# A change to a kernel

A Trainium2 kernel in raw Bass. Each change is traced through the code before it is run; then its result is given, and at the end why.

## The inputs

From the reference program:

~~~python
D_MODEL = 1024
BATCH = 1
SEQ = 512
DEPTH = 2
N_EVEN = (DEPTH + 1) // 2
N_ODD = DEPTH // 2
ALPHA = (2 * DEPTH) ** 0.25
BETA = (8 * DEPTH) ** -0.25
LN_EPS = 1e-5
MLSTM_HEADS = 4
RET_HEADS = 4
HEAD_DIM = D_MODEL // 8
MLSTM_W = MLSTM_HEADS * HEAD_DIM
RET_W = RET_HEADS * HEAD_DIM
CHUNK = 128
CONV_WIDTH = 4
IN0_SPLITS = (MLSTM_W, 2 * MLSTM_W, 3 * MLSTM_W, 4 * MLSTM_W,
              4 * MLSTM_W + MLSTM_HEADS, 4 * MLSTM_W + 2 * MLSTM_HEADS,
              4 * MLSTM_W + 2 * MLSTM_HEADS + RET_W,
              4 * MLSTM_W + 2 * MLSTM_HEADS + 2 * RET_W,
              4 * MLSTM_W + 2 * MLSTM_HEADS + 3 * RET_W)
IN0_COLS = 4 * MLSTM_W + 2 * MLSTM_HEADS + 4 * RET_W
DIL_HEADS = 8
DIL_DH = D_MODEL // 16
DIL_W = DIL_HEADS * DIL_DH
DIL_CONFIGS = ((128, 1), (512, 4), (2048, 16))
IN1_COLS = len(DIL_CONFIGS) * 3 * DIL_W
N_EXPERTS = 32
N_GROUPS = 4
EXPERTS_PER_GROUP = N_EXPERTS // N_GROUPS
TOP_K = 2
D_EXPERT = D_MODEL // 4
MOE_BLOCK = 128
def setup_inputs(seed: int = 0) -> dict:
    key = jax.random.key(seed)
    ks = jax.random.split(key, 18)
    f32 = jnp.float32
    def nrm(k, shape, scale):
        return jax.random.normal(k, shape, f32) * scale
    return {
        "x": nrm(ks[0], (BATCH, SEQ, D_MODEL), 1.0),
        "w_in_even": nrm(ks[1], (N_EVEN, D_MODEL, IN0_COLS), D_MODEL ** -0.5),
        "i_bias": nrm(ks[2], (N_EVEN, MLSTM_HEADS), 0.1),
        "f_bias": jnp.linspace(3.0, 6.0, MLSTM_HEADS)[None] + nrm(ks[3], (N_EVEN, MLSTM_HEADS), 0.1),
        "conv_w": nrm(ks[4], (N_EVEN, CONV_WIDTH, 2 * MLSTM_W), CONV_WIDTH ** -0.5),
        "conv_b": nrm(ks[5], (N_EVEN, 2 * MLSTM_W), 0.02),
        "mlstm_norm_g": 1.0 + nrm(ks[6], (N_EVEN, MLSTM_W), 0.02),
        "ret_norm_g": 1.0 + nrm(ks[7], (N_EVEN, RET_W), 0.02),
        "w_out_even": nrm(ks[8], (N_EVEN, MLSTM_W + RET_W, D_MODEL), (MLSTM_W + RET_W) ** -0.5 * BETA),
        "w_in_odd": nrm(ks[9], (N_ODD, D_MODEL, IN1_COLS), D_MODEL ** -0.5),
        "w_out_odd": nrm(ks[10], (N_ODD, DIL_W, D_MODEL), DIL_W ** -0.5 * BETA),
        "router_w": nrm(ks[11], (D_MODEL, N_EXPERTS), D_MODEL ** -0.5),
        "router_bias": nrm(ks[12], (N_EXPERTS,), 0.01),
        "w_gate": nrm(ks[13], (DEPTH, N_EXPERTS, D_MODEL, D_EXPERT), D_MODEL ** -0.5),
        "w_up": nrm(ks[14], (DEPTH, N_EXPERTS, D_MODEL, D_EXPERT), D_MODEL ** -0.5),
        "w_down": nrm(ks[15], (DEPTH, N_EXPERTS, D_EXPERT, D_MODEL), D_EXPERT ** -0.5 * BETA),
        "ln_g": 1.0 + nrm(ks[16], (DEPTH, 2, D_MODEL), 0.02),
        "ln_b": nrm(ks[17], (DEPTH, 2, D_MODEL), 0.02),
    }
def setup_inputs(seed=0):
    import zlib
    import numpy as np
    out = dict(_drawn_inputs(seed))
    spreads = {}
    factors = {'i_bias': 200.0, 'conv_b': 3.12, 'ret_norm_g': 3.468}
    for name, (base, spread) in spreads.items():
        noise = np.random.default_rng([zlib.crc32(name.encode()), seed]).standard_normal(out[name].shape)
        drawn = base * np.exp(spread * noise) if base else spread * noise
        out[name] = __import__('jax').numpy.asarray(drawn.astype(out[name].dtype))
    for name, factor in factors.items():
        out[name] = (out[name] * factor).astype(out[name].dtype)
    return out
~~~

## The kernel

This version passes the check below. Parts that the changes do not touch are left out, as marked.

~~~python
import concourse.bass as bass
from concourse import mybir
from contextlib import ExitStack, contextmanager
class Count:
    def __init__(self, eng, name="count"):
        self.eng, self.reg = eng, eng.alloc_register(name)
    def wait(self, sem, value, met):
        self.eng.reg_mov(self.reg, value)
        value = self.eng.snap(self.reg)
        self.eng.wait_ge(met, 1)
        self.eng.wait_ge(sem, value)
class Order:
# ... lines 13 to 15 left out
    def __call__(self, ins, plain=False):
# ... lines 17 to 24 left out
    def rolled(self, i, per_iter, iters):
# ... lines 26 to 29 left out
        self.loop, self.n = None, start + per_iter * iters
def trunk(nc, x, w_in_even, i_bias, f_bias, conv_w, conv_b, mlstm_norm_g, ret_norm_g, w_out_even,
# ... lines 32 to 36 left out
    P = 128
    T, D = x.shape[1], x.shape[2]
    NT, KT = T // P, D // P
# ... lines 40 to 46 left out
    NFIX = 9
    TRIP = 6
    NCOL = NFIX + 3 * TRIP + 3
# ... lines 50 to 64 left out
    with ctx:
        KB = 1024
        BASE = 20 * KB
        class Zone:
            def __init__(self, start, size):
                self.at, self.end = start, start + size
            def take(self, name, shape, dt):
                n = 1
                for s in shape[1:]:
                    n *= s
                n *= 2 if dt == bf16 else 4
                t = nc.alloc_sbuf_tensor_at(name, shape, dt, offset=self.at)
                self.at += (n + 31) // 32 * 32
                assert self.at <= self.end, name
                return t
        spare = Zone(4 * KB, 12 * KB)
        lnab = spare.take("lnab", [P, 2, D], f32)
        xs = spare.take("xs", [P, D], f32)
        router_z = Zone(12 * KB, 4 * KB)
# ... lines 84 to 86 left out
        low = Zone(BASE - 4 * KB, KB)
# ... lines 88 to 93 left out
        const = Zone(BASE, 18 * KB)
# ... lines 95 to 98 left out
        before = const.take("before", [P, P], bf16)
# ... lines 100 to 112 left out
        rwg1 = Zone(const.at + KB, KB).take("rwg1", [P, KT, E], f32)
        router_z = Zone(const.at, KB)
# ... lines 115 to 118 left out
        cwr = Zone(const.at, 4 * KB).take("cwr", [5, D], f32)
        lngb_z = Zone(const.at, 8 * KB)
# ... lines 121 to 123 left out
        lngb_z = Zone(const.at, 8 * KB)
        sc = [[lngb_z.take(f"sc{i}{b}", [P, T], f32) for b in range(2)] for i in range(2)]
        lngb_z = Zone(const.at, 8 * KB)
        dd1 = lngb_z.take("dd1", [P, 1280], f32)
        mbd = lngb_z.take("mbd", [P, NT, P], f32)
        wdx = Zone(const.at, 8 * KB).take("wdx", [P, 2, D], f32)
# ... lines 130 to 137 left out
        h = Zone(BASE + 18 * KB, 16 * KB).take("h", [P, NT, D], f32)
        wgx = Zone(BASE + 18 * KB, 16 * KB).take("wgx", [P, 2, KT, F], f32)
        z = Zone(BASE + 18 * KB, 16 * KB)
        pt = [z.take(f"pt{i}", [P, 1280], f32) for i in range(2)]
        dd = [z.take("dd0", [P, 1280], f32), dd1]
        XZ = BASE + 34 * KB
        z = Zone(XZ, 32 * KB)
        xt_hi = z.take("xt_hi", [P, KT, T], f32r)
        xt_lo = z.take("xt_lo", [P, KT, T], f32r)
        R = BASE + 66 * KB
        z = Zone(R, 48 * KB)
        raw = [z.take(f"raw{i}", [P, 4, C], f32) for i in range(2)]
        wh = [z.take(f"wh{i}", [P, 4, C], f32r) for i in range(2)]
        wl = [z.take(f"wl{i}", [P, 4, C], f32r) for i in range(2)]
        z = Zone(R + 48 * KB, 90 * KB)
        zy = Zone(z.at, 32 * KB)
        ymt_hi = zy.take("ymt_hi", [P, NH, T], f32r)
        ymt_lo = zy.take("ymt_lo", [P, NH, T], f32r)
        yrt_hi = zy.take("yrt_hi", [P, NH, T], f32r)
        yrt_lo = zy.take("yrt_lo", [P, NH, T], f32r)
        qk = z.take("qk", [P, 2, 2, NH, T], f32)
        v = z.take("v", [P, 2, NT, NH, VW], f32)
        pads = Zone(z.at, 8 * KB)
        wif_hl = pads.take("wif_hl", [P, KT, P], f32r)
        glo = pads.take("glo", [64, T], f32)
        og = z.take("og", [P, 2, NT, NH * HD], f32)
        mb = z.take("mb", [P, NH, T], f32)
        rows = z.take("rows", [64, T], f32)
        mrow = z.take("mrow", [4, T], f32)
        zf = z.take("zf", [4, T], f32)
        ex = z.take("ex", [4, T], f32)
        gn = z.take("gn", [P, 2, NH * HD], f32)
        hm = z.take("hm", [P, NT, HD], f32)
        mvr = z.take("mvr", [P, 4 * NT, 2], f32)
        z = Zone(R + 48 * KB, 90 * KB)
        yo_hi, yo_lo = (Zone(z.at + i * 8 * KB, 8 * KB).take(s, [P, NT, T], f32r)
# ... lines 174 to 186 stand in the diff
        place1 = tail_z.take("place1", [P, T], f32)
        twice = tail_z.take("twice", [P, T], f32)
        pz = Zone(z.at, 16 * KB)
        near_t = pz.take("near_t", [P, 448], f32)
        jdiff = pz.take("jdiff", [P, 224], i32)
        quarter = pz.take("quarter", [P, 224], i32)
        rest = pz.take("rest", [P, 224], f32)
        jfloat = pz.take("jfloat", [P, 224], f32)
        pts[0] = [z.take(f"pts0{b}", [P, NT * T], f32) for b in range(2)]
        v3 = z.take("v3", [P, 3, NT, 8 * DH], f32)
        near1 = z.take("near1", [P, 2, 224], f32)
        wgu, wd = [], []
        for i, at in enumerate((34, 82, 130)):
            z = Zone(BASE + at * KB, 48 * KB)
            wgu.append(z.take(f"wgu{i}", [P, 2, 2, KT, F], f32))
            wd.append(z.take(f"wd{i}", [P, 2, 2, D], f32))
        z = Zone(BASE + 130 * KB, 32 * KB)
        y2 = [z.take(f"y2{i}", [P, 2 * D], f32) for i in range(NT)]
        A = BASE + 178 * KB
        ht = Zone(A, 16 * KB).take("ht", [P, KT, T], f32)
        z = Zone(A, 16 * KB)
        xg = [z.take(f"xg{i}", [P, D], f32) for i in range(3)]
        xgt = z.take("xgt", [P, KT, P], f32)
        z = Zone(A + 16 * KB, 8 * KB)
        yt = [z.take(f"yt{i}", [P, D], f32) for i in range(2)]
        cmp = Zone(A + 16 * KB, 3 * KB).take("cmp", [1, NOVER, E], f32)
        z = Zone(A + 16 * KB, 8 * KB)
        sel = z.take("sel", [P, NT, E], f32)
        msel = z.take("msel", [P, NT, E], f32)
        m8g = z.take("m8g", [P, NT, 4, 8], f32)
        t1 = z.take("t1", [P, 2, NT, E], f32)
        pos = z.take("pos", [P, NT, E], f32)
# ... lines 219 to 232 left out
        z = Zone(A + 24 * KB, 2 * KB)
# ... lines 234 to 249 left out
        z = Zone(20480 - 3 * KB, 3 * KB)
# ... lines 251 to 253 left out
        z = Zone(20480 - 3 * KB, 3 * KB)
# ... lines 255 to 258 left out
        z = Zone(20480 - 3 * KB, 3 * KB)
# ... lines 260 to 262 left out
        bank = [ctx.enter_context(nc.psum_tensor(f"bank{i}", [P, 512], f32)) for i in range(8)]
# ... lines 264 to 279 left out
        READ, NEG_ABS, ROWS, UC = 1, 2, 3, 4
# ... lines 281 to 286 left out
        w_hi, w_lo = sem("w_hi_ready"), sem("w_lo_ready")
# ... lines 288 to 322 left out
        (xg_tr, xgt_a, xgt_d, gu_done, sg_ready, hh_ready, ht_tr, ht_sb, dn_done, ya_ready,
# ... lines 324 to 337 left out
        U_WOUT, U_ODD, U_WOUT2 = 16, 20, 38
# ... lines 339 to 342 left out
        def raw_of(u, slot):
            return early[slot] if u in (U_ODD, U_ODD + 1) else raw[slot]
# ... lines 345 to 356 left out
        def loads_of(u):
            c = (u - U_ODD) // 2
# ... lines 359 to 366 left out
        def _(sp):
# ... lines 368 to 373 left out
            def load_unit(u, slot, w, row0, col):
                sp.wait_ge(w_lo, u + 1)
                sp.dma_start(raw[slot][:, :, :], unit_src(w, row0, col)).then_inc(raw_in[slot], 16)
            def load_ln(n):
                if n == 1 or n == 3:
                    sp.wait_ge(dn_done[n // 2], 4)
# ... lines 380 to 407 left out
            def refill(l, s, experts, q, at=0):
                sp.wait_ge(gu_half[l], q - 2)
                load_gate_up(l, s, experts, at, (0,))
                sp.wait_ge(gu_done[l], q - 2)
                load_gate_up(l, s, experts, at, (1,))
            def load_pair(l, s, experts, q=None):
                if q is not None:
                    refill(l, s, experts, q)
                else:
                    load_gate_up(l, s, experts)
                if q is not None:
                    sp.wait_ge(dn_done[l], q - 2)
                load_down(l, s, experts)
            def odd_unit(m):
                (g, o), dst = ODD[m // 2], raw_of(U_ODD + m, m % 2)
                w = xo.rearrange("(p k) c -> p k c", k=KT)[:, 4 * (m % 2):4 * (m % 2) + 4, :]
                if o is None:
                    sp.dma_start(dst[:, :, :], w[:, :, 2 * C:3 * C]).then_inc(raw_in[m % 2], 16)
                    return
                src = w.rearrange("p k (g s o c) -> p k g s o c", g=3, s=3, o=2)
                for i in range(2):
                    part = src[:, :, i + 1, 2, o, :] if g is None else src[:, :, g, i, o, :]
                    sp.dma_start(dst[:, :, 256 * i:256 * (i + 1)], part).then_inc(raw_in[m % 2], 16)
            def expert_weights(l):
                refill(l, 0, (7,), 3, at=1)
                for q in range(4, NFIX):
                    refill(l, q % 3, (2 * q, 2 * q + 1), q)
                sp.wait_ge(blk_ready, l + 1)
                iters = sp.value_load(ni[0:1, 0:1], min_val=1, max_val=3)
                with sp.Fori(0, iters) as it:
                    for j in range(TRIP):
                        e = [sp.value_load(be[0:1, ds(2 * TRIP * it + (2 * j + b), 1)], min_val=0, max_val=E - 1)
                             for b in range(2)]
# ... lines 441 to 450 stand in the diff
                for t in range(NT):
                    sp.dma_start(y2[t][:, :], y_rows[l][2 * t * P:2 * (t + 1) * P, :]
                                 .rearrange("(p c) d -> p (c d)", c=2)).then_inc(y2_in[t], 16)
                load_ln(2 * l + 1)
            def zero_rows(n):
                l, at = n // 4, 2 * P * (n % 4)
                if n == 0:
                    sp.wait_ge(consts, 1)
                sp.dma_start(y_rows[l][at:at + 2 * P, :].rearrange("(p c) d -> p c d", c=2),
                             lnab[:, 0:1, :].to_broadcast([P, 2, D])).then_inc(y_zero, 16)
            for u in range(1, 2 * 8):
                load_unit(u, u % 2, xe, u % 2 * 4 * P, slice(CHUNK_COL[u // 2], CHUNK_COL[u // 2] + C))
                if 4 <= u < 12:
                    zero_rows(u - 4)
            sp.wait_ge(y_zero, 8 * 16)
            load_ln(0)
            for u in range(4):
                half, c = u // 2, u % 2
                if u == 3:
                    sp.wait_ge(o_ready, 8)
                    for t in range(NT):
                        sp.dma_start(h[:, t, :], x[0, t * P:(t + 1) * P, :]).then_inc(x_in[t], 16)
                load_unit(U_WOUT + u, c, woe, half * 4 * P, slice(c * C, (c + 1) * C))
            sp.wait_ge(unit_done, U_WOUT + 2)
            load_gate_up(0, 0, (0, 1))
            sp.wait_ge(xt_ps, KT + 2 * NH)
            load_gate_up(0, 2, (5,), at=1)
            load_down(0, 2, (4, 5))
            sp.wait_ge(unit_done, U_WOUT + 2 + 2)
            load_down(0, 1, (2, 3))
            sp.wait_ge(w_lo, U_ODD + 2)
            load_down(0, 0, (0, 1))
            sp.wait_ge(tile_out, NT)
            load_gate_up(0, 1, (2, 3), parts=(0,))
            sp.wait_ge(unit_done, U_ODD + 2)
            load_gate_up(0, 1, (2, 3), parts=(1,))
            sp.wait_ge(rows_out, 16 * NT)
            load_gate_up(0, 2, (4,))
            sp.wait_ge(xg_in[0][0], 16)
# ... lines 490 to 495 stand in the diff
                odd_unit(m)
                if m == 8:
                    load_ln(2)
            for c in range(2):
                load_unit(U_WOUT2 + c, c, woo, 0, slice(c * C, (c + 1) * C))
            sp.wait_ge(unit_done, U_WOUT2 + 2)
            load_gate_up(1, 0, (0, 1))
            sp.wait_ge(w_lo, U_WOUT2 + 2 + 2)
            load_down(1, 0, (0, 1))
            sp.wait_ge(yl, 4)
            load_pair(1, 2, (4, 5))
            sp.wait_ge(tile_out, 2 * NT)
            load_gate_up(1, 1, (2, 3), parts=(1,))
            sp.wait_ge(unit_done, U_WOUT2 + 2 + 2)
            load_gate_up(1, 1, (2, 3), parts=(0,))
            sp.wait_ge(rows_out, 2 * 16 * NT)
            load_down(1, 1, (2, 3))
            sp.wait_ge(xg_in[1][0], 16)
            load_extra(1)
            expert_weights(1)
            load_y(1)
            for t in range(NT):
                wait_ln(sp, t)
                sp.dma_start(out[0, t * P:(t + 1) * P, :], h[:, t, :]).then_inc(out_stored, 16)
            sp.wait_ge(out_stored, 16 * NT)
        @block.gpsimd
        def _(pool):
            link = Order(pool, pool_o)
            column_reg = pool.alloc_register("column")
            def column(value):
                pool.reg_mov(column_reg, value)
                return pool.snap(column_reg, min_val=0, max_val=NCOL - 1)
# ... lines 528 to 584 left out
            def dispatch(l):
# ... lines 586 to 604 left out
                for q in range(NFIX):
# ... lines 606 to 612 left out
                iters = pool.value_load(ni[0:1, 0:1], min_val=1, max_val=3)
                with pool.Fori(0, iters) as it, moved.rolled(it, 2 * TRIP, 0):
                    for j in range(TRIP):
                        q, s, par = TRIP * it + (NFIX + j), (NFIX + j) % 3, (NFIX + j) % 2
# ... lines 617 to 621 left out
                        link.count.wait(y_out[l][par], (TRIP // 2 * 16) * it + 16 * ((NFIX + j) // 2), consts)
# ... lines 623 to 626 left out
                for s in range(3):
                    link.count.wait(xg_in[l][s], (TRIP // 3 * 16) * iters + 16 * ((NFIX + 5 - s) // 3), consts)
                col = column(TRIP * iters + NFIX)
                pool.tensor_copy(last_to[:, :], td[:, ds(col, 1)]).then_inc(last_in, 1)
                link.count.wait(dn_done[l], TRIP * iters + NFIX, consts)
                pool.iota(twice[:, :], pattern=[[2, T]], base=0, channel_multiplier=0, **exact).then_inc(last_in, 1)
                for par in range(2):
                    link.count.wait(y_out[l][par], (TRIP // 2 * 16) * iters + 16 * ((NFIX + 1 - par) // 2), consts)
# ... lines 635 to 643 left out
        def _(act):
# ... lines 645 to 649 left out
            def split_unit(u, slot):
                act.wait_ge(raw_in[slot], 16 * loads_of(u))
                act.wait_ge(unit_done, u + 1)
                act.activation(wh[slot][:, :, :], raw_of(u, slot)[:, :, :], ACT.Copy).then_inc(w_hi, 1)
# ... lines 654 to 785 left out
            def experts(l):
# ... lines 787 to 796 left out
                def pair(q, par, first):
                    act.wait_ge(gu_done[l], q + 1)
                    if not first:
                        act.wait_ge(hh_ready[l], q)
                    act.activation(sg[:, :], bank[2][:, 0:F], ACT.Silu).then_inc(sg_ready[l], 1)
                    act.wait_ge(ht_tr[l], q + 1)
                    if not first:
                        act.wait_ge(dn_done[l], q)
                    act.activation(htt[:, :, :], bank[4][:, 0:2 * P].rearrange("p (k t) -> p k t", t=P),
                                   ACT.Copy).then_inc(ht_sb[l], 1)
                    keep_rows(q + 1)
                    act.wait_ge(dn_done[l], q + 1)
                def keep_y(par):
                    act.activation(yt[par][:, 0:512], bank[5][:, :], ACT.Copy).then_inc(ya_ready[l], 1)
                act.wait_ge(blk_ready, l + 1)
                keep_rows(0)
                for q in range(NFIX):
                    pair(q, q % 2, q == 0)
                    if q + 3 < NFIX:
                        s = q % 3
                        for b in range(2 if q else 1):
                            act.dma_start(wd[s][:, b, :, :].rearrange("p k n -> p (k n)"),
                                          w_down[l][2 * (q + 3) + b:2 * (q + 3) + b + 1]
                                          .rearrange("a (p k) n -> p (a k n)", p=P)).then_inc(wd_in[l][s], 16)
                    if q >= 2:
                        act.wait_ge(y_out[l][q % 2], 16 * (q // 2))
                    keep_y(q % 2)
                iters = act.value_load(ni[0:1, 0:1], min_val=1, max_val=3)
                with act.Fori(0, iters) as it:
                    for j in range(TRIP):
                        par = (NFIX + j) % 2
                        pair(TRIP * it + (NFIX + j), par, False)
                        act.wait_ge(y_out[l][par], (TRIP // 2 * 16) * it + 16 * ((NFIX + j) // 2))
                        keep_y(par)
                def first_rows(t):
# ... lines 832 to 840 stand in the diff
                act.wait_ge(ht_tr[l], last + 1)
                act.wait_ge(dn_done[l], last)
# ... lines 843 to 854 stand in the diff
                    act.activation(h[:, t, C:D], bank[4 + t][:, :], ACT.Identity, scale=rstd[:, t:t + 1],
                                   bias=nmr[:, 8 + t:9 + t]).then_inc(n_act, 1)
                for k in range(KT):
                    act.wait_ge(xt_tr, KT // 2 * half + k // 2 + 1)
                    act.activation(xt_t[:, k, 256 * half:256 * (half + 1)], turned(half, k), ACT.Identity,
                                   scale=lnx[:, 0, k:k + 1], bias=lnx[:, 1, k:k + 1]).then_inc(xt_a, 1)
# ... lines 861 to 869 stand in the diff
                else:
                    act.wait_ge(unit_done, U_ODD + 2 * c + 4)
                g, o = ODD[c]
                if o is None:
                    ins = act.activation(v3[:, 0, i, :], bank[i][:, :], ACT.Copy)
                elif g is None:
                    ins = act.activation(v3[:, 1:3, i, 256 * o:256 * (o + 1)],
                                         bank[i][:, :].rearrange("p (g c) -> p g c", g=2), ACT.Copy)
                elif g == 0:
                    ins = act.activation(kg0[:, 2 * o + i - 2, :], bank[i][:, :], ACT.Copy)
                else:
                    ins = act.activation(k12[:, 2 * o + i - 2, g - 1, :].rearrange("p (a j) -> p a j", a=4),
                                         perm(bank[i][:, :]), ACT.Copy)
                ins.then_inc(kept[i], 1)
            def exps(n):
                hp, t = divmod(n, NT)
                act.wait_ge(nm_ready, n + 1)
                for b in range(2):
                    s = sc[n % 2][b][:, (0 if t else P):T]
                    ins = act.activation(s, s, ACT.Exp, scale=SLOPES[2 * hp + b], bias=nm[:, n, b:b + 1],
                                         accum_out=dn[:, n, b:b + 1])
                ins.then_inc(p_ready, 1)
            def keep_weights(n):
                hp, t = divmod(n, NT)
                act.wait_ge(t_ready, n + 1)
                if t == 0 and hp in (1, 2):
                    act.wait_ge(o2_ready, hp)
                lo = 0 if t else P
                act.activation(pts[hp // 3][0][:, T * t + lo:T * (t + 1)], bank[4 + 2 * (n % 2)][:, lo:T], ACT.Copy)\
                   .then_inc(pta, 1)
            def heads_hi(hp):
                act.wait_ge(o2_ready, hp + 1)
                act.activation(in_row_order(yo_hi[:, hp, :]), in_step_order(bank[3 if hp == 2 else 6][:, :]), ACT.Copy).then_inc(yh, 1)
            for m in range(16):
                if m:
                    split_unit(U_ODD + m + 1, (m + 1) % 2)
# ... lines 906 to 915 left out
            split_unit(U_ODD + 17, 1)
# ... lines 917 to 941 left out
        def _(dve):
            link = Order(dve, dve_o)
            dve.sem_inc(w_lo, 2)
# ... lines 945 to 949 left out
            def split_unit(u, slot):
                dve.wait_ge(w_hi, u + 1)
                dve.tensor_tensor(wl[slot][:, :, :], raw_of(u, slot)[:, :, :], wh[slot][:, :, :], ALU.subtract)\
                   .then_inc(w_lo, 1)
# ... lines 954 to 975 left out
            dve.tensor_tensor(wl[0][:, 2:4, :], raw[0][:, 2:4, :], wh[0][:, 2:4, :], ALU.subtract).then_inc(w_lo, 1)
# ... lines 977 to 1229 left out
            def route(l):
# ... lines 1231 to 1307 left out
                dve.tensor_copy(be[0:1, 0:2 * TRIP + 2], row128[0:1, 2 * NFIX:E])
# ... lines 1309 to 1311 left out
            def experts(l):
# ... lines 1313 to 1320 left out
                def pair(q, first):
# ... lines 1322 to 1326 left out
                    dve.wait_ge(dn_done[l], q + 1)
# ... lines 1328 to 1334 left out
                       .then_inc(xs_ready[l], 1)
                def gate_diagonal(n):
                    if n >= 2:
                        dve.wait_ge(ga_ps, 2 * NT * l + n - 1)
                    dve.tensor_scalar(rw[:, 4 * (n % 2):4 * (n % 2) + 4, :].rearrange("p k e -> p (k e)"), ident[:, :],
                                      ga[:, n // NT, n % NT:n % NT + 1], None, ALU.mult).then_inc(ga_diag, 1)
                def last_places():
                    dve.wait_ge(last_in, 2 * (l + 1))
                    dve.wait_ge(ga_ps, 2 * NT * (l + 1))
                    link(dve.tensor_copy(last_tof[:, 0:1], last_to[:, :]))
                    link(dve.tensor_scalar(last_tof[:, 1:2], last_tof[:, 0:1], 1.0, None, ALU.subtract))
                    dve.scalar_tensor_tensor(place[:, :], twice[:, :], last_tof[:, 0:1], bank[3][:, :], ALU.is_equal, ALU.mult)
                    link(dve.scalar_tensor_tensor(place1[:, :], twice[:, :], last_tof[:, 1:2], bank[7][:, :],
                                                  ALU.is_equal, ALU.mult))
                    dve.tensor_tensor(place[:, :], place[:, :], place1[:, :], ALU.add).then_inc(place_ready, 1)
                dve.wait_ge(ln_in, 32 * (2 * l + 1))
                keep_rows(0)
                residual_rows(0, 0)
                for q in range(NFIX):
                    pair(q, q == 0)
                    if q >= 2:
                        dve.wait_ge(y_out[l][q % 2], 16 * (q // 2))
                    keep_y(q % 2)
                    residual_rows(q + 1, (q + 1) % 3)
                    if q < 2 * NT:
                        gate_diagonal(q)
                iters = dve.value_load(ni[0:1, 0:1], min_val=1, max_val=3)
                with dve.Fori(0, iters) as it:
                    for j in range(TRIP):
                        par = (NFIX + j) % 2
                        pair(TRIP * it + (NFIX + j), False)
                        dve.wait_ge(y_out[l][par], (TRIP // 2 * 16) * it + 16 * ((NFIX + j) // 2))
                        keep_y(par)
# ... lines 1368 to 1386 stand in the diff
                   .then_inc(y2_both, 1)
            def add_last(t, l):
                hs = h[:, t, 0:C]
                dve.wait_ge(y2_both, NT * l + t + 1)
                dve.wait_ge(halves_ps, 2 * (NT * l + t) + 1)
                link(dve.tensor_tensor(hs, hs, bank[t][:, :], ALU.add))
                tile_stats(t, 0)
                dve.wait_ge(halves_ps, 2 * (NT * l + t) + 2)
                return dve.bn_stats(stat[:, 2 * t + 1, :], bank[4 + t][:, :])
            def scales_and_left(half):
                at = 2 * half
                for t in (at, at + 1):
                    ins = dve.bn_aggr(mv[:, t, :], stat[:, 2 * t:2 * t + 2, :])
                link(ins)
                rsqrt(mv[:, at:at + 2, 1], 2, at)
                dve.scalar_tensor_tensor(nmr[:, 8 + at:10 + at], mv[:, at:at + 2, 0], -1.0, rstd[:, at:at + 2],
                                         ALU.mult, ALU.mult).then_inc(ls_ready, 1)
                dve.wait_ge(ls_ready, half + 1)
                for t in (at, at + 1):
                    dve.tensor_scalar(h[:, t, 0:C], h[:, t, 0:C], rstd[:, t:t + 1], nmr[:, 8 + t:9 + t],
                                      ALU.mult, ALU.add).then_inc(n_dve, 1)
            def split_turned(half, ks):
                cols = slice(256 * half, 256 * (half + 1))
                for k in ks:
                    dve.wait_ge(xt_a, KT * half + k + 2)
                    link(dve.tensor_copy(xt_hi[:, k:k + 2, cols], xt_t[:, k:k + 2, cols]))
# ... lines 1413 to 1427 stand in the diff
                dve.wait_ge(ln_in, 2 * 32)
                for t in range(NT):
                    link(dve.tensor_tensor(h[:, t, :], h[:, t, :], lngb[:, 0, :], ALU.mult))
                    link(dve.tensor_tensor(h[:, t, :], h[:, t, :], lngb[:, 1, :], ALU.add))
            for t in range(NT):
                dve.wait_ge(x_in[t], 32)
            out_norm(0)
            route(0)
            experts(0)
            turn_and_split()
            def q_scales():
                for i in range(8):
                    ins = dve.memset(qsc[64 * (i % 2):64 * (i % 2) + 64, i // 2:i // 2 + 1], DH ** -0.5 / SLOPES[i])
                for a in range(4):
                    for i in range(2):
                        ins = dve.memset(acol[32 * a:32 * (a + 1), i:i + 1], float((127 + i) * a))
                link(ins)
            def distances():
                dve.wait_ge(near_ready, 1)
                far_ = near_t[:, :].rearrange("p (g c) -> p g c", g=2)
                link(dve.tensor_scalar(near0[:, :], near0[:, :], acol[:, 0:1], None, ALU.add))
                link(dve.tensor_scalar(near_t[:, 0:256], near0[:, :], 0.0, -BIG, ALU.is_gt, ALU.mult))
                link(dve.scalar_tensor_tensor(near0[:, P:256], near0[:, P:256], 0.0, near_t[:, P:256], ALU.add, ALU.add))
                link(dve.tensor_scalar(near_t[:, 0:P], near0[:, 0:P], -float(P), -BIG, ALU.is_lt, ALU.mult))
                link(dve.tensor_tensor(near0[:, 0:P], near0[:, 0:P], near_t[:, 0:P], ALU.add))
                link(dve.tensor_scalar(near1[:, :, :], near1[:, :, :], acol[:, 1:2], None, ALU.add))
                link(dve.tensor_scalar(far_, near1[:, :, :], 0.0, -BIG, ALU.is_gt, ALU.mult))
                link(dve.tensor_tensor(near1[:, :, :], near1[:, :, :], far_, ALU.add))
                link(dve.tensor_scalar(quarter[:, :], jdiff[:, :], 2, None, ALU.arith_shift_right))
                link(dve.tensor_copy(rest[:, :], quarter[:, :]))
                link(dve.tensor_copy(jfloat[:, :], jdiff[:, :]))
                link(dve.scalar_tensor_tensor(rest[:, :], rest[:, :], -4.0, jfloat[:, :], ALU.mult, ALU.add))
                link(dve.scalar_tensor_tensor(near1[:, 1, :], rest[:, :], -BIG, near1[:, 1, :], ALU.mult, ALU.add))
# ... lines 1461 to 1512 left out
            for m in range(16):
                if m:
                    split_unit(U_ODD + m + 1, (m + 1) % 2)
# ... lines 1516 to 1532 left out
                    keep_weights(m - 6)
            split_unit(U_ODD + 17, 1)
            biased(8)
            divide(8)
            biased(9)
            keep_weights(8)
            divide(9)
            biased(10)
            keep_weights(9)
            divide(10)
            biased(11)
            keep_weights(10)
            divide(11)
            split_unit(U_WOUT2, 0)
            biased(12)
            keep_weights(11)
            divide(12)
            keep_odd(8, 0)
            biased(13)
            keep_weights(12)
            divide(13)
            keep_odd(8, 1)
            biased(14)
            keep_weights(13)
            divide(14)
            biased(15)
            keep_weights(14)
            divide(15)
            heads_lo(2)
            split_unit(U_WOUT2 + 1, 1)
            keep_weights(15)
            heads_lo(3)
            out_norm(1)
# ... lines 1566 to 1574 stand in the diff
        def _(pe):
            pe.sem_inc(unit_done, 2)
            def keep_warm(n, b=7):
                for _ in range(n):
                    pe.matmul(bank[b][:, :], ident[:, :], dist[:, :], start=True, stop=True)
            def in_order(xp, k, i):
                return xp[:, k, i * P:(i + 1) * P]
            def by_residue(xp, k, i):
                return perm(xp[:, k, :])[:, i, :]
            pe.wait_ge(early_consts, IDENT)
            for t in range(NT):
                pe.wait_ge(x_in[t], 16)
                for k in range(KT):
                    ins = pe.transpose(bank[k][:, t * P:(t + 1) * P], h[:, t, k * P:(k + 1) * P], ident[:, :])
                    if t == NT - 1:
                        ins.then_inc(xt_ps, 1)
            def taps():
                pe.wait_ge(cw_in, 32)
                pe.wait_ge(xt_l, KT)
                for k in range(8):
                    ins = pe.transpose(bank[6][:, 5 * k:5 * k + 5], cwr[0:5, k * P:(k + 1) * P], ident[0:5, 0:5])
                ins.then_inc(small_ps, 1)
            def gates():
                pe.wait_ge(gate_lo, 1)
                for k in range(KT):
                    if k:
                        pe.matmul(bank[7][0:64, :], wif_hl[:, k, 0:64], xt_lo[:, k, :], start=False, stop=False)
                    ins = pe.matmul(bank[7][:, :], wif_hl[:, k, :], xt_hi[:, k, :], start=(k == 0), stop=(k == KT - 1))
                    if k == 0:
                        pe.matmul(bank[7][0:64, :], wif_hl[:, k, 0:64], xt_lo[:, k, :], start=False, stop=False)
                ins.then_inc(small_ps, 1)
            def u_cols():
                pe.wait_ge(gate_dve, ROWS)
# ... lines 1608 to 1614 left out
            def even_part(u, tiles):
                c, half, slot = u // 2, u % 2, u % 2
                if tiles[0] == 0:
                    if u:
                        pe.wait_ge(w_lo, u + 3)
                    else:
                        pe.wait_ge(first_lo, 1)
                for i in tiles:
                    if half == 0 and c:
                        pe.wait_ge(kept[i], c)
                    for kk in range(4):
                        k = 4 * half + kk
                        if u == 0 and i == 0 and kk == 2:
                            pe.wait_ge(w_lo, 3)
# ... lines 1629 to 1640 left out
            def out_part(c, tiles):
                if tiles[0] == 0:
                    pe.wait_ge(w_lo, U_WOUT + c + 3)
# ... lines 1644 to 1693 left out
            def out_and_logits(l, hi, lo, u, first):
                def tile(t, c):
                    out_tile(hi, lo, t, c, first)
                pe.wait_ge(w_lo, u + 3)
                tile(0, 0)
                tile(1, 0)
                pe.wait_ge(w_lo, u + 4)
# ... lines 1701 to 1807 left out
            def experts(l):
# ... lines 1809 to 1859 left out
                def down(q, s, extra=False):
# ... lines 1861 to 1867 left out
                    ins.then_inc(dn_done[l], 1)
# ... lines 1869 to 1873 left out
                def add_last_rows():
                    pe.wait_ge(place_ready, l + 1)
                    pe.wait_ge(ya_ready[l], TRIP * iters + (NFIX + 1))
                    pe.wait_ge(yd_ready[l], TRIP * iters + (NFIX + 1))
                    for t in range(NT):
                        to = place[:, t * P:(t + 1) * P]
                        pe.matmul(bank[t][:, :], to, yt[NFIX % 2][:, 0:C], start=True, stop=True).then_inc(halves_ps, 1)
                        pe.matmul(bank[4 + t][:, :], to, yt[NFIX % 2][:, C:D], start=True, stop=False)
# ... lines 1882 to 1887 left out
                for q in range(NFIX):
# ... lines 1889 to 1903 left out
                iters = pe.value_load(ni[0:1, 0:1], min_val=1, max_val=3)
                with pe.Fori(0, iters) as it:
                    for j in range(TRIP):
                        q, q0 = TRIP * it + (NFIX + j), NFIX + j
                        s, n = q0 % 3, (q0 + 1) % 3
                        gate_up(q, s, (TRIP // 3 * 64) * it + 64 * (q0 // 3 + 1) - (0 if s else 32), False)
                        pe.wait_ge(xg_in[l][n], (TRIP // 3 * 16) * it + 16 * ((q0 + 1) // 3 + 1))
                        turn(q + 1, n)
                        hidden_t(q, False)
                        residual(q, False)
                        pe.wait_ge(wd_in[l][s], (TRIP // 3 * 32) * it + 32 * (q0 // 3 + 1) - (0 if s else 16))
                        down(q, s)
                last, s = TRIP * iters + NFIX, NFIX % 3
                gate_up(last, s, (TRIP // 3 * 64) * iters + 64 * (NFIX // 3 + 1) - 32, False)
                hidden_t(last, False)
                residual(last, False)
                pe.wait_ge(wd_in[l][s], (TRIP // 3 * 32) * iters + 32 * (NFIX // 3 + 1) - 16)
                down(last, s)
                add_last_rows()
            router(0)
            experts(0)
            def turn_half(half):
                pe.wait_ge(n_act, 2 * half + 2)
                pe.wait_ge(n_dve, 2 * half + 2)
                if half:
                    pe.wait_ge(xt_a, 4)
                for k in range(KT):
                    for j in range(2):
                        ins = pe.transpose(turned(half, k)[:, j * P:(j + 1) * P], h[:, 2 * half + j, k:D:KT], ident[:, :])
                    if k % 2:
                        ins.then_inc(xt_tr, 1)
            def first_part(v, half):
                if half == 0:
                    pe.wait_ge(w_lo, U_ODD + v + 3)
                pe.wait_ge(xt_l, 2 * KT + 4 * half + 2 * (v + 1))
                cols = slice(256 * half, 256 * (half + 1))
                for i in (2, 0, 1, 3) if v == 0 and half == 0 else range(4):
                    if v == 0 and half == 0 and i == 0:
                        pe.wait_ge(xt_a, KT)
                    if v == 0 and half == 0 and i == 3:
                        pe.wait_ge(xt_l, 2 * KT + 3)
                    for kk in range(4):
                        k = 4 * v + kk
                        for n, (xp, wp) in enumerate(((xt_hi, wh), (xt_hi, wl), (xt_lo, wh))):
                            ins = pe.matmul(bank[i][:, cols], wp[v][:, kk, i * P:(i + 1) * P], xp[:, k, cols],
                                            start=(k == 0 and n == 0), stop=(k == 7 and n == 2))
                    if half and v and i < 3:
                        ins.then_inc(bank_done, 1)
                if half:
                    ins.then_inc(unit_done, 1)
            turn_half(0)
            first_part(0, 0)
            turn_half(1)
            first_part(1, 0)
            first_part(0, 1)
            first_part(1, 1)
            def odd_part(v, tiles):
                c, half, slot = v // 2, v % 2, v % 2
                g, o = ODD[c]
                if tiles[0] == 0:
                    pe.wait_ge(w_lo, U_ODD + v + 3)
                for i in tiles:
                    if half == 0:
                        pe.wait_ge(kept[i], 8 + c)
                    for kk in range(4):
                        k = 4 * half + kk
                        for n, (xp, wp) in enumerate(((xt_hi, wh), (xt_hi, wl), (xt_lo, wh))):
                            if o is None:
                                a, b = in_order(xp, k, i), wp[slot][:, kk, :]
                            elif g is None:
                                a, b = by_residue(xp, k, i), wp[slot][:, kk, :]
                            else:
                                a, b = wp[slot][:, kk, i * P:(i + 1) * P], xp[:, k, :]
                            ins = pe.matmul(bank[i][:, :], a, b, start=(k == 0 and n == 0), stop=(k == 7 and n == 2))
                    if half and i < 3:
                        ins.then_inc(bank_done, 1)
# ... lines 1980 to 2084 left out
            pe.wait_ge(w_lo, U_WOUT2 + 3)
# ... lines 2086 to 2092 left out
            pe.wait_ge(w_lo, U_WOUT2 + 4)
# ... lines 2094 to 2129 left out
~~~

## The check

Each version is built for the chip and then run in the instruction-level simulator with its race detector on. The run must end, and the outputs must be finite and agree with the reference within bounds. A version can fail by a data race, a semaphore race, a deadlock, NaN or inf, wrong values, a read of memory that it has not written, or a refusal by the build. The simulator fills memory that was never written with NaN and refuses most reads of bytes that still belong to an earlier tile.

## Change 1, to the kernel above

~~~diff
--- before.py
+++ after.py
@@ -174,13 +174,13 @@
                         for i, s in enumerate(("yo_hi", "yo_lo")))
         early_z = Zone(z.at, 16 * KB)
         early = [early_z.take(f"early{i}", [P, 4, C], f32) for i in range(2)]
-        xt_t = Zone(z.at, 16 * KB).take("xt_t", [P, KT, T], f32)
         qg0 = z.take("qg0", [P, NT, T], f32)
         kg0 = z.take("kg0", [P, NT, T], f32)
         pts = [[], []]
         pts[1].append(Zone(z.at, 8 * KB).take("pts10", [P, NT * T], f32))
         q12 = z.take("q12", [P, NT, 2, T], f32)
         pts[1].append(Zone(z.at, 8 * KB).take("pts11", [P, NT * T], f32))
+        xt_t = Zone(z.at, 16 * KB).take("xt_t", [P, KT, T], f32)
         k12 = z.take("k12", [P, NT, 2, T], f32)
         tail_z = Zone(z.at, 6 * KB)
         place = tail_z.take("place", [P, T], f32)
@@ -441,10 +441,6 @@
                         load_pair(l, (NFIX + j) % 3, e, TRIP * it + (NFIX + j))
                 e = [sp.value_load(be[0:1, ds(2 * TRIP * iters + b, 1)], min_val=0, max_val=E - 1) for b in range(2)]
                 load_pair(l, NFIX % 3, e, TRIP * iters + NFIX)
-                if l == 0:
-                    sp.wait_ge(dn_done[0], TRIP * iters + (NFIX - 1))
-                    for m in range(2):
-                        odd_unit(m)
                 return iters
             def load_y(l):
                 sp.wait_ge(moe_done, l + 1)
@@ -490,6 +486,8 @@
             load_extra(0)
             iters = expert_weights(0)
             load_y(0)
+            for m in range(2):
+                odd_unit(m)
             sp.wait_ge(dn_done[0], TRIP * iters + (NFIX + 1))
             for m in range(2, 18):
                 sp.wait_ge(w_lo, U_ODD + m + 1)
@@ -832,9 +830,6 @@
                     act.wait_ge(y2_in[t], 16 * (l + 1))
                     act.activation(h[:, t, :], y2[t][:, 0:D], ACT.Identity, scale=ga[:, 0, t:t + 1]).then_inc(y2_first, 1)
                 last = TRIP * iters + NFIX
-                if l == 0:
-                    for u in range(2):
-                        split_unit(U_ODD + u, u)
                 act.wait_ge(gu_done[l], last + 1)
                 act.wait_ge(hh_ready[l], last)
                 act.activation(sg[:, :], bank[2][:, 0:F], ACT.Silu).then_inc(sg_ready[l], 1)
@@ -843,12 +838,13 @@
                 act.activation(htt[:, :, :], bank[4][:, 0:2 * P].rearrange("p (k t) -> p k t", t=P),
                                ACT.Copy).then_inc(ht_sb[l], 1)
                 first_rows(0)
-                first_rows(1)
                 act.wait_ge(dn_done[l], last + 1)
                 act.wait_ge(y_out[l][NFIX % 2], (TRIP // 2 * 16) * iters + 16 * (NFIX // 2))
                 keep_y(NFIX % 2)
-                first_rows(2)
-                first_rows(3)
+                for t in range(1, NT):
+                    first_rows(t)
+                if l == 0:
+                    split_unit(U_ODD, 0)
             def turned_half(half):
                 act.wait_ge(ls_ready, half + 1)
                 for t in (2 * half, 2 * half + 1):
@@ -861,9 +857,9 @@
             router(0)
             experts(0)
             act.wait_ge(late_in, ALL_LATE)
-            act.wait_ge(w_lo, U_ODD + 4)
-            for half in range(2):
-                turned_half(half)
+            turned_half(0)
+            split_unit(U_ODD + 1, 1)
+            turned_half(1)
             def keep_odd(c, i):
                 if i < 3:
                     act.wait_ge(bank_done, 3 * (8 + c) + i + 1)
@@ -1368,19 +1364,12 @@
                         residual_rows(TRIP * it + (NFIX + j + 1), (NFIX + j + 1) % 3)
                 last = TRIP * iters + NFIX
                 last_places()
-                if l == 0:
-                    split_unit(U_ODD, 0)
                 dve.wait_ge(sg_ready[l], last + 1)
                 dve.wait_ge(ht_tr[l], last)
                 dve.tensor_tensor(hh[:, :], sg[:, :], bank[2][:, F:2 * F], ALU.mult).then_inc(hh_ready[l], 1)
-                if l == 0:
-                    split_unit(U_ODD + 1, 1)
-                add_second(0, l)
-                add_second(1, l)
                 dve.wait_ge(dn_done[l], last + 1)
                 dve.wait_ge(y_out[l][NFIX % 2], (TRIP // 2 * 16) * iters + 16 * (NFIX // 2))
                 keep_y(NFIX % 2)
-                add_second(2, l)
             def add_second(t, l):
                 dve.wait_ge(y2_first, NT * l + t + 1)
                 dve.scalar_tensor_tensor(h[:, t, :], y2[t][:, D:2 * D], ga[:, 1, t:t + 1], h[:, t, :], ALU.mult, ALU.add)\
@@ -1413,15 +1402,20 @@
                     dve.tensor_tensor(xt_lo[:, k:k + 2, cols], xt_t[:, k:k + 2, cols], xt_hi[:, k:k + 2, cols],
                                       ALU.subtract).then_inc(xt_l, 1)
             def turn_and_split():
-                add_last(0, 0)
+                for t in range(2):
+                    add_second(t, 0)
+                    ins = add_last(t, 0)
+                add_second(2, 0)
                 add_second(3, 0)
-                link(add_last(1, 0))
+                link(ins)
                 scales_and_left(0)
+                split_unit(U_ODD, 0)
+                split_turned(0, (0, 2))
                 add_last(2, 0)
-                split_turned(0, (0, 2))
                 link(add_last(3, 0))
                 split_turned(0, (4, 6))
                 scales_and_left(1)
+                split_unit(U_ODD + 1, 1)
                 split_turned(1, (0, 2, 4, 6))
             def gain_and_bias():
                 dve.wait_ge(xt_tr, KT)
@@ -1566,9 +1560,8 @@
             route(1)
             experts(1)
             for t in range(NT):
+                add_second(t, 1)
                 ins = add_last(t, 1)
-                if t == 0:
-                    add_second(3, 1)
             link(ins)
             layer_norm()
         @block.tensor
~~~

### Trace

**Step 1. The hunks, in order.**
- Allocation: `xt_t` (16 KiB) moves from the bytes of `early`/`qg0`/`kg0` to the bytes of `k12`/`pts11`.
- SP `expert_weights`: the early `odd_unit(0)`, `odd_unit(1)` and their wait on `dn_done[0]` go.
- SP main: both loads are now issued after `load_y(0)`.
- ACT `experts`: the `split_unit(U_ODD + u, u)` for two units that stood before the last pair goes. `first_rows(1..3)` move behind `keep_y`, and `split_unit(U_ODD, 0)` closes layer 0.
- ACT main: the wait on `w_lo` at `U_ODD + 4` goes. The order becomes `turned_half(0)`, `split_unit(U_ODD + 1, 1)`, `turned_half(1)`.
- DVE `experts`: two splits and three `add_second` calls leave.
- DVE `turn_and_split`: these are put in a new order, and `split_turned(0, (0, 2))` now precedes `add_last(2, 0)`.
- DVE layer 1: `add_second(t, 1)` and `add_last(t, 1)` alternate.

**Step 2. Where does `xt_t` land?** With `z.at` at BASE+114 KiB, `early` takes 114–130, `qg0` 114–122, `kg0` 122–130 and `q12` 130–146. `xt_t` takes 146–162, as does `k12`. No zone grows. Other owners of 146–162 are the upper half of `wgu2` (130–162) and `y2[2]`, `y2[3]` (146–154 and 154–162).

**Step 3. Can ACT write `xt_t` while DVE still reads `y2[2]` or `y2[3]`?** `turned_half(0)` starts with `act.wait_ge(ls_ready, half + 1)`. DVE issues `add_second(2, 0)` and `add_second(3, 0)`, then `link(ins)`, then `scales_and_left(0)`, whose late instruction raises `ls_ready`. The Trainium skill's PSUM page calls the VectorE queue strict FIFO. Its Vector page also warns that the pipeline flush is no data-visibility fence for same-engine reads after writes. Here the need is only that two older reads have ended before a later instruction, several linked steps on, completes. ACT's own reads of `y2` in `first_rows` come earlier on ACT, and their results are awaited through `y2_first`. This overlay is ordered.

**Step 4. Are the early loads safe without their `dn_done` wait?** They write 114–130, which is `wd1`. The last block has slot `NFIX % 3` = 0, so slot 1 was last used by block `TRIP * iters + 7`. `load_y` first waits `moe_done`. Pool waits `dn_done[l]` at `TRIP * iters + NFIX` before its closing work, which is stronger than the removed `NFIX - 1`. The increment of `moe_done` itself is in lines left out. The `y2` loads into `wgu2` need the same ordering.

**Step 5. Do the splits deadlock in the new order?** `w_lo` starts at 2, so unit u brings it to u+3.
- ACT splits unit 20 at the end of `experts(0)`, after all `first_rows`; the load needs only SP.
- DVE splits unit 20 after `scales_and_left(0)`, giving `w_lo` 23.
- ACT runs `turned_half(0)`, which needs `ls_ready` 1 and PE's `turn_half(0)`; both precede any wait on unit 21.
- ACT splits unit 21, then waits `ls_ready` 2. DVE reaches that before its own split of unit 21.
- SP's `m = 2` waits `w_lo` 23 and `m = 3` waits 24; both arrive.

No cycle appears. `early` is overwritten by `qg0`/`kg0` only after `bank_done`, hence after both splits.

**Step 6. Are the sums in PSUM still read before PE reuses the banks?** `add_last_rows` leaves token tile t in `bank[t]` (left half) and `bank[4 + t]` (right half). `add_last(t, 0)` reads them through `dve.tensor_tensor(hs, hs, bank[t][:, :], ALU.add)` and `bn_stats` of `bank[4 + t]`. Tiles 0 and 1 are read before `ls_ready` 1, so banks 0, 1, 4 and 5 are finished on DVE by then. Tiles 2 and 3 are read later. The bank map of `turned` is in lines left out, so `turn_half` is not judged. `first_part` is printed.

**Step 7. `first_part(0, 0)` by hand.** Its waits are `w_lo` at `U_ODD + 0 + 3` = 23 and `xt_l` at `2 * KT + 0 + 2` = 18. Then `for i in (2, 0, 1, 3)` makes bank 2 the first target: matmuls write `bank[2][:, 0:256]` with `start=True` at k=0, n=0. The wait `xt_a` at `KT` guards i = 0, and `xt_l` at `2 * KT + 3` = 19 guards i = 3. Nothing further guards i = 2.

Before the change, DVE ran `add_last(2, 0)`, then `split_turned(0, (0, 2))`. The two increments that carry `xt_l` from 16 to 18 therefore came after bank 2 had been read, and 18 doubled as the release of bank 2.

After it, DVE runs `split_unit(U_ODD, 0)` (`w_lo` 23), `split_turned(0, (0, 2))` (k=0 gives 17, k=2 gives 18), and only then `add_last(2, 0)`. When `xt_l` is 18, both PE waits are met while DVE has yet to read `bank[2]`.

**Step 8. Does another wait order the two?** PE before this point is `turn_half(0)`, waiting `n_act` 2 and `n_dve` 2, both raised before `add_last(2, 0)`. Inside `add_last(2, 0)` the waits are `y2_both` 3 and `halves_ps` 5, already met and not tied to `first_part`. So PE's write to bank 2, columns 0–255, and DVE's read of all 512 columns are unordered. The skill's PSUM page says a TensorE write against a VectorE access in one bank and quadrant is not arbitrated and raises a collision.

**Step 9. Remaining places.** Bank 3 stays safe: `xt_l` 19 comes from `split_turned(0, (4, 6))`, after `link(add_last(3, 0))`. Layer 1's alternating loop waits `y2_first` and `y2_both` per tile, and ACT supplies `first_rows` in order.

**Step 10. Weighing.** The moved `xt_t` and the early loads hold on the printed lines, and no wait is left unmet. The swap of `split_turned(0, (0, 2))` and `add_last(2, 0)` removes the only release of bank 2, on every schedule. The forecast is that the race detector will report PE's matmul into bank 2 against DVE's read of it, before any output can be compared.

Verdict before the run: it fails with a data race (chance of passing: 4 in 100).

### Result

The version failed with a data race.

~~~text
PsumBankConflict: PSUM bank conflict (core 0): PE WRITE(bank2) and the earlier DVE READ(bank2) both use PSUM bank 2, partitions 0-31, and nothing orders them: the earlier instruction is DVE instruction #659 and engine PE is only synchronized with DVE instructions through #658.
Prior Instruction I-4955 : DVE TensorTensor wait:S[last_rows_halves_in_psum]>=5 out=[dt.float32@h_101_set+2048:[[4096, 128], [1, 512]]] in=[dt.float32@h_101_set+2048:[[4096, 128], [1, 512]], dt.float32@bank2_set:[[512, 128], [1, 512]]] op=AluOpType.add  update:S[dve_order]++1
Current Instruction I-8374 :  PE Matmult wait:S[xt_lo_ready]>=18 out=[dt.float32@bank2_set:[[512, 128], [1, 256]]] in=[dt.float32r@xt_hi_106_set:[[4096, 128], [1, 256]], dt.float32r@wh0_110_set+256:[[2048, 128], [1, 128]]] start_tensor_calc=True stop_tensor_calc=False tile_size=(128, 128) tile_position=(0, 0) 
~~~

## Trying a fix

Steps 7 and 8 found this: DVE #659 is the add in `add_last(2, 0)`, and PE's matmul into bank 2 waits only `xt_lo_ready` 18. One repair is to put that read before increment 18; swapping the two DVE calls back does so without another wait on PE.

~~~diff
--- before.py
+++ after.py
@@ -1411,6 +1411,6 @@
                 scales_and_left(0)
                 split_unit(U_ODD, 0)
+                add_last(2, 0)
                 split_turned(0, (0, 2))
-                add_last(2, 0)
                 link(add_last(3, 0))
                 split_turned(0, (4, 6))
~~~

`xt_l` reaches 18 only after the linked read of bank 2, and 19 still follows the read of bank 3. `add_last(2, 0)` needs `y2_both` 3 and `halves_ps` 6, both supplied before `turn_half(0)`, so no wait becomes circular, and no count or space total changes. The remaining risk is a second fault behind the first, in the moved `xt_t`, the early loads or left-out lines such as the bank map of `turned`; the printed orderings speak against one. Chance of passing: 88 in 100.

The patched version passed the check.

The pass confirms that the race on bank 2 is gone and that no second fault stood behind it in the simulator; the patched version was not run on a chip. The patch cures the fault and adds no wait. It gives up one line of the change: `split_turned(0, (0, 2))` no longer runs ahead of `add_last(2, 0)`. The text before the run says that PE's matmul waits only `xt_lo_ready` 18. `first_part(0, 0)` also waits `w_lo` at 23, but DVE raises that in `split_unit(U_ODD, 0)`, before either of the two calls, so it does not protect bank 2.

## Why change 1 failed

The rule comes from the code's synchronization and the message: in this kernel, PE may write a bank in partition quadrants that DVE reads only after a wait that implies DVE has finished reading them. In the passing kernel no wait named bank 2; the place of `add_last(2, 0)` ahead of the first `xt_l` increments protected it.

A run on a chip would be harmed if the two accesses met: the Trainium skill's PSUM page says that hardware does not arbitrate them, raises an error and mostly gives the colliding reader wrong data. PE could also overwrite the sum before it is read.

The trace in hindsight. The trace's forecast was right, and steps 7 and 8 decided it.

Four wordings fall short. Step 1: "`first_rows(1..3)` move behind `keep_y`" is wrong for tiles 2 and 3, which already stood behind it; only `first_rows(1)` moves. Step 2: the list of other owners of 146–162 leaves out `pts11`, which step 1 names, and `v`, which is taken right after the 32 KiB `qk` that starts at 114; `wgu2` is loaded over it in both versions, so nothing changes. Step 5: "overwritten by `qg0`/`kg0` only after `bank_done`" is wrong for i = 3, since `bank_done` is awaited only if `i < 3`; the other branch waits `unit_done`. The lines that fill `qg0` are left out. Step 8: its list of the waits in `add_last(2, 0)`, "`y2_both` 3 and `halves_ps` 5", omits `halves_ps` 6, which comes after the bank 2 read and changes nothing.

Step 4 rested on the unseen `moe_done` increment, step 6 on the unseen `turned`. The patched version keeps the moved `xt_t`, the later loads and the new places of the splits, and its pass shows no fault there in the simulator.

To carry over. When a change reorders reads of PSUM banks against the semaphore increments that let PE go on, check for each bank, in the order in which PE first rewrites it, that some count PE awaits before that write is still reached only after that bank's last read.
